# Decay stage of the gated linear attention: ScalarE work order and the engine for the end-decayed keys reworked

A Trainium2 kernel in raw Bass, reviewed for correctness before it was run.

## The reference

~~~python
import jax
import jax.numpy as jnp
from jax import lax
import numpy as np
D_MODEL = 1024
BATCH = 1
SEQ = 1024
DEPTH = 1
MIX_WIDTH = D_MODEL
GLA_WIDTH = MIX_WIDTH // 2
POOL_WIDTH = MIX_WIDTH - GLA_WIDTH
GLA_HEADS = 4
GLA_DV = GLA_WIDTH // GLA_HEADS
GLA_DK = GLA_DV // 2
GLA_KEY_WIDTH = GLA_HEADS * GLA_DK
GLA_GATE_RANK = 16
GLA_TAU = 16.0
GLA_CHUNK = 64
POOL_WINDOWS = (2, 4, 8, 16)
POOL_GROUPS = len(POOL_WINDOWS)
POOL_GROUP_WIDTH = POOL_WIDTH // POOL_GROUPS
PEER_HEADS = 8
PEER_NKEYS = 128
PEER_EXPERTS = PEER_NKEYS * PEER_NKEYS
PEER_QDIM = 256
PEER_HALF = PEER_QDIM // 2
PEER_TOPK = 16
PEER_TOKEN_BLOCK = 128
N_MOD = 6
EPS = 1e-6
IN_SIZES = (GLA_KEY_WIDTH, GLA_KEY_WIDTH, GLA_WIDTH, GLA_WIDTH, GLA_GATE_RANK, GLA_GATE_RANK, POOL_WIDTH)
IN_COLS = sum(IN_SIZES)
IN_SPLITS = tuple(int(s) for s in np.cumsum(IN_SIZES)[:-1])
kernel_name = "hybrid_gla_pool_peer_encoder_layer"
def rmsnorm(x, g):
    xf = x.astype(jnp.float32)
    y = xf * lax.rsqrt(jnp.mean(xf * xf, axis=-1, keepdims=True) + EPS)
    return (y * g.astype(jnp.float32)).astype(x.dtype)
def gla_chunked(q, k, v, log_a, strict):
    B, H, S, dk = q.shape
    dv = v.shape[-1]
    C = GLA_CHUNK
    n = S // C
    qc = q.reshape(B, H, n, C, dk).astype(jnp.float32)
    kc = k.reshape(B, H, n, C, dk).astype(jnp.float32)
    vc = v.reshape(B, H, n, C, dv).astype(jnp.float32)
    b = jnp.cumsum(log_a.reshape(B, H, n, C, dk), axis=3)
    b_last = b[:, :, :, -1:, :]
    q_dec = qc * jnp.exp(b)
    k_inv = kc * jnp.exp(-b)
    k_end = kc * jnp.exp(b_last - b)
    scores = jnp.einsum('bhnid,bhnjd->bhnij', q_dec, k_inv)
    mask = jnp.tril(jnp.ones((C, C), dtype=bool), k=-1 if strict else 0)
    scores = jnp.where(mask, scores, 0.0)
    o_intra = jnp.einsum('bhnij,bhnjv->bhniv', scores, vc)
    u = jnp.einsum('bhnjd,bhnjv->bhndv', k_end, vc)
    gamma = jnp.exp(b_last[:, :, :, 0, :])
    def step(state, inp):
        g_n, u_n = inp
        return g_n[..., None] * state + u_n, state
    init = jnp.zeros((B, H, dk, dv), jnp.float32)
    _, s_prev = lax.scan(step, init, (jnp.moveaxis(gamma, 2, 0), jnp.moveaxis(u, 2, 0)))
    s_prev = jnp.moveaxis(s_prev, 0, 2)
    o_inter = jnp.einsum('bhnid,bhndv->bhniv', q_dec, s_prev)
    return (o_intra + o_inter).reshape(B, H, S, dv)
def gla_group(q, k, v, r, af, ab, w_af, b_af, w_ab, b_ab, g_head):
    B, S, _ = q.shape
    def heads(t, d):
        return t.reshape(B, S, GLA_HEADS, d).transpose(0, 2, 1, 3)
    qh = heads(q, GLA_DK) * (GLA_DK ** -0.5)
    kh = heads(k, GLA_DK)
    vh = heads(v, GLA_DV)
    log_af = jax.nn.log_sigmoid((af @ w_af + b_af).astype(jnp.float32)) / GLA_TAU
    log_ab = jax.nn.log_sigmoid((ab @ w_ab + b_ab).astype(jnp.float32)) / GLA_TAU
    o_f = gla_chunked(qh, kh, vh, heads(log_af, GLA_DK), strict=False)
    o_b = jnp.flip(gla_chunked(jnp.flip(qh, 2), jnp.flip(kh, 2), jnp.flip(vh, 2),
                               jnp.flip(heads(log_ab, GLA_DK), 2), strict=True), 2)
    o = jnp.transpose(o_f + o_b, (0, 2, 1, 3)).astype(q.dtype)
    o = rmsnorm(o, g_head.reshape(GLA_HEADS, GLA_DV)).reshape(B, S, GLA_WIDTH)
    return o * jax.nn.silu(r)
def pool_group(p, w_pool, pool_scale):
    B, S, W = p.shape
    pf = p.astype(jnp.float32)
    cs = jnp.concatenate([jnp.zeros((B, 1, W), jnp.float32), jnp.cumsum(pf, axis=1)], axis=1)
    pos = jnp.arange(S)
    outs = []
    for gi, w in enumerate(POOL_WINDOWS):
        sl = slice(gi * POOL_GROUP_WIDTH, (gi + 1) * POOL_GROUP_WIDTH)
        lo = jnp.clip(pos - w // 2, 0, S)
        hi = jnp.clip(pos + w // 2, 0, S)
        seg = cs[:, :, sl]
        total = seg[:, hi] - seg[:, lo]
        count = (hi - lo).astype(jnp.float32)[None, :, None]
        outs.append(total / count - pf[:, :, sl])
    pooled = jnp.stack(outs, axis=2).astype(p.dtype)
    y = jnp.einsum('bsgc,gcd->bsgd', pooled, w_pool)
    return y.reshape(B, S, POOL_WIDTH) * pool_scale
def peer_ffn(h, w_q, sub_keys, u_tab, v_tab):
    B, S, D = h.shape
    T = B * S
    K = PEER_TOPK
    ht = h.reshape(T, D)
    q = (ht @ w_q).reshape(T, PEER_HEADS, 2, PEER_HALF)
    s = jnp.einsum('thpd,hpnd->thpn', q, sub_keys).astype(jnp.float32)
    vals, idx = lax.top_k(s, K)
    cand = vals[:, :, 0, :, None] + vals[:, :, 1, None, :]
    top_s, top_pos = lax.top_k(cand.reshape(T, PEER_HEADS, K * K), K)
    i1 = jnp.take_along_axis(idx[:, :, 0], top_pos // K, axis=-1)
    i2 = jnp.take_along_axis(idx[:, :, 1], top_pos % K, axis=-1)
    experts = (i1 * PEER_NKEYS + i2).reshape(T, PEER_HEADS * K)
    gates = jax.nn.softmax(top_s, axis=-1).reshape(T, PEER_HEADS * K)
    nb = T // PEER_TOKEN_BLOCK
    def block(args):
        xb, eb, gb = args
        a = jax.nn.gelu(jnp.einsum('td,ted->te', xb, u_tab[eb]), approximate=False)
        coeff = (gb * a.astype(jnp.float32)).astype(xb.dtype)
        return jnp.einsum('te,ted->td', coeff, v_tab[eb])
    y = lax.map(block, (ht.reshape(nb, PEER_TOKEN_BLOCK, D),
                        experts.reshape(nb, PEER_TOKEN_BLOCK, PEER_HEADS * K),
                        gates.reshape(nb, PEER_TOKEN_BLOCK, PEER_HEADS * K)))
    return y.reshape(B, S, D)
def setup_inputs(seed: int = 0) -> dict:
    key = jax.random.key(seed)
    ks = jax.random.split(key, 24)
    L, D = DEPTH, D_MODEL
    f32 = jnp.float32
    def nrm(k, shape, scale):
        return jax.random.normal(k, shape, f32) * scale
    def gain(k, shape):
        return 1.0 + 0.01 * jax.random.normal(k, shape, f32)
    return {
        "x": jax.random.normal(ks[0], (BATCH, SEQ, D), f32),
        "c": jax.random.normal(ks[1], (BATCH, D), f32),
        "w_mod": nrm(ks[2], (L, D, N_MOD * D), 0.5 * D ** -0.5),
        "b_mod": nrm(ks[3], (L, N_MOD * D), 0.01),
        "g_pre_mix": gain(ks[4], (L, D)),
        "g_post_mix": gain(ks[5], (L, D)),
        "w_in": nrm(ks[6], (L, D, IN_COLS), D ** -0.5),
        "w_alpha_f": nrm(ks[7], (L, GLA_GATE_RANK, GLA_KEY_WIDTH), GLA_GATE_RANK ** -0.5),
        "b_alpha_f": nrm(ks[8], (L, GLA_KEY_WIDTH), 0.01),
        "w_alpha_b": nrm(ks[9], (L, GLA_GATE_RANK, GLA_KEY_WIDTH), GLA_GATE_RANK ** -0.5),
        "b_alpha_b": nrm(ks[10], (L, GLA_KEY_WIDTH), 0.01),
        "g_gla_head": gain(ks[11], (L, GLA_WIDTH)),
        "w_pool": nrm(ks[12], (L, POOL_GROUPS, POOL_GROUP_WIDTH, POOL_GROUP_WIDTH), POOL_GROUP_WIDTH ** -0.5),
        "pool_scale": gain(ks[13], (L, POOL_WIDTH)),
        "w_out": nrm(ks[14], (L, MIX_WIDTH, D), MIX_WIDTH ** -0.5),
        "g_pre_ffn": gain(ks[15], (L, D)),
        "g_post_ffn": gain(ks[16], (L, D)),
        "w_peer_q": nrm(ks[17], (L, D, PEER_HEADS * PEER_QDIM), D ** -0.5),
        "peer_sub_keys": nrm(ks[18], (L, PEER_HEADS, 2, PEER_NKEYS, PEER_HALF), PEER_HALF ** -0.5),
        "peer_u": nrm(ks[19], (L, PEER_EXPERTS, D), D ** -0.5),
        "peer_v": nrm(ks[20], (L, PEER_EXPERTS, D), PEER_HEADS ** -0.5),
    }
def reference(x, c, w_mod, b_mod, g_pre_mix, g_post_mix, w_in, w_alpha_f, b_alpha_f, w_alpha_b, b_alpha_b,
              g_gla_head, w_pool, pool_scale, w_out, g_pre_ffn, g_post_ffn, w_peer_q, peer_sub_keys,
              peer_u, peer_v):
    cond = jax.nn.silu(c)
    for l in range(DEPTH):
        mod = cond @ w_mod[l] + b_mod[l]
        sh1, sc1, gt1, sh2, sc2, gt2 = [m[:, None, :] for m in jnp.split(mod, N_MOD, axis=-1)]
        h = rmsnorm(x, g_pre_mix[l]) * (1 + sc1) + sh1
        z = h @ w_in[l]
        q, k, v, r, af, ab, p = jnp.split(z, IN_SPLITS, axis=-1)
        o_gla = gla_group(q, k, v, r, af, ab, w_alpha_f[l], b_alpha_f[l], w_alpha_b[l], b_alpha_b[l],
                          g_gla_head[l])
        o_pool = pool_group(p, w_pool[l], pool_scale[l])
        mix = jnp.concatenate([o_gla.astype(x.dtype), o_pool.astype(x.dtype)], axis=-1) @ w_out[l]
        x = x + gt1 * rmsnorm(mix, g_post_mix[l])
        h2 = rmsnorm(x, g_pre_ffn[l]) * (1 + sc2) + sh2
        y = peer_ffn(h2, w_peer_q[l], peer_sub_keys[l], peer_u[l], peer_v[l])
        x = x + gt2 * rmsnorm(y, g_post_ffn[l])
    return x
_drawn_inputs = setup_inputs
def setup_inputs(seed=0):
    import zlib
    import numpy as np
    out = dict(_drawn_inputs(seed))
    spreads = {}
    factors = {'g_pre_mix': 2.835,
     'g_post_mix': 3.119,
     'b_alpha_f': 7.443,
     'b_alpha_b': 6.528,
     'g_gla_head': 4.303,
     'pool_scale': 3.539,
     'g_post_ffn': 8.0}
    for name, (base, spread) in spreads.items():
        noise = np.random.default_rng([zlib.crc32(name.encode()), seed]).standard_normal(out[name].shape)
        drawn = base * np.exp(spread * noise) if base else spread * noise
        out[name] = jnp.asarray(drawn.astype(out[name].dtype))
    for name, factor in factors.items():
        out[name] = (out[name] * factor).astype(out[name].dtype)
    return out
~~~

## The kernel before

This version passed the check below.

Parts that the change does not touch are left out, as marked.

~~~python
from contextlib import ExitStack
import numpy as np
import concourse.bass as bass
from concourse import mybir
F32 = mybir.dt.float32
F32R = mybir.dt.float32r
U32 = mybir.dt.uint32
ALU = mybir.AluOpType
ACT = mybir.ActivationFunctionType
AX = mybir.AxisListType.X
P = 128
D = 1024
S = 1024
KC = D // P
TT = S // P
HALF = 512
N_MOD = 6
EPS = 1e-6
GLA_HEADS, GLA_DK, GLA_DV = 4, 64, 128
PAIRS = GLA_HEADS // 2
CHUNK = 64
NCHUNK = S // CHUNK
TAU = 16.0
RANK = 16
WINDOWS = (2, 4, 8, 16)
PAD = WINDOWS[-1] // 2
HEADS, NKEYS, TOPK = 8, 128, 16
QTILES = 2 * HEADS
TOK = 16
GTOK = P // 2
BLOCK_STEPS = GTOK // TOK
STEPS = TT * HEADS
LOWEST = -3.0e38
VECS = [("b_mod", N_MOD * KC), ("g_pre_mix", KC), ("g_post_mix", KC), ("b_alpha_f", PAIRS),
        ("b_alpha_b", PAIRS), ("g_gla_head", GLA_HEADS), ("pool_scale", 4), ("g_pre_ffn", KC), ("g_post_ffn", KC)]
VCOL = {}
for _name, _n in VECS:
    VCOL[_name] = (sum(n for _, n in VCOL.values()), _n)
NVEC = sum(n for _, n in VECS)
MOD_TILES = N_MOD * KC
MOD_FIRST = 2 * KC
MOD_LOAD = 2
MOD_PER_PAIR = 5
QKRP = 12
# ... lines 45 to 59 left out
def layer(nc, t_in, out):
    g = Layer(nc, t_in, out)
    with ExitStack() as ctx:
        def sem(name):
            return ctx.enter_context(nc.semaphore(name))
        def small(name, shape, dt=F32):
            return ctx.enter_context(nc.sbuf_tensor(name, shape, dt))
        g.sem = sem
        g.x1_d = nc.dram_tensor("x1_d", (TT, P, D), F32, kind="Internal").ap()
        g.s_d = nc.dram_tensor("s_d", (TT * HEADS, P, 2, NKEYS), F32, kind="Internal").ap()
        g.act_d = nc.dram_tensor("act_d", (NKEYS, P, S), F32, kind="Internal").ap()
        g.gate_d = nc.dram_tensor("gate_d", (S // GTOK, P, NKEYS, GTOK), F32, kind="Internal").ap()
# ... lines 72 to 94 left out
        with nc.psum_tensor("mix0", [P, D], F32) as mix0, nc.psum_tensor("mix1", [P, D], F32) as mix1:
# ... lines 96 to 99 left out
        expert_sweep_2(g)
def modulate_transposed(g, tag, xn, hf, tp, scale, shift, sems, act, dve, pe):
    s_tp, s_hf, s_hi, s_lo = sems
    if pe is not None:
# ... lines 104 to 109 left out
    if act is not None:
        for k in range(KC):
# ... lines 112 to 114 left out
            act.activation(hf[k % 2][:], tp[k % 2][:], ACT.Identity, bias=shift[:, k:k + 1],
                           scale=scale[:, k:k + 1]).then_inc(s_hf, 1)
    if dve is not None:
        for k in range(KC):
# ... lines 119 to 122 left out
def mod_column(g, dve, col, w):
    return dve.scalar_tensor_tensor(w, w, 1.0, g.silu_row[:], ALU.mult, ALU.mult, accum_out=g.mod[:, bass.ds(col, 1)])
def modulation(g):
    nc, i, sem = g.nc, g.i, g.sem
# ... lines 127 to 144 left out
    with nc.psum_tensor("tp_a0", [P, S], F32) as tp0, nc.psum_tensor("tp_a1", [P, S], F32) as tp1, nc.Block() as block:
# ... lines 146 to 160 left out
        def _(act):
# ... lines 162 to 169 left out
            act.wait_ge(eps_ready, 1)
            act.activation(g.rstd[:, 0:TT], g.ssq[:, 0:TT], ACT.Sqrt, scale=1.0 / D, bias=g.eps[:]).then_inc(root_ready, 1)
            act.wait_ge(cols_ready, 1)
            modulate_transposed(g, "a", x, hf, tp, g.scale1, g.mod[:, 0:KC], sems, act, None, None)
# ... lines 174 to 177 left out
        def _(dve):
# ... lines 179 to 182 left out
            for t in range(TT):
                last = dve.tensor_scalar(x[:, t, :], x[:, t, :], g.rstd[:, t:t + 1], None, ALU.mult)
            last.then_inc(xn_ready, 1)
            dve.wait_ge(silu_ready, 1)
# ... lines 187 to 192 left out
            dve.drain()
            dve.scalar_tensor_tensor(g.scale1[:], g.mod[:, KC:2 * KC], 1.0, g.vec("g_pre_mix"), ALU.add, ALU.mult)\
               .then_inc(cols_ready, 1)
            for n in range(MOD_FIRST, early):
# ... lines 197 to 207 left out
def projections(g):
# ... lines 209 to 226 left out
    POOL_AT = {2: 0, 4: 1, 6: 2}
    ROWS_AT = {4: 0, 6: 1, 7: 2}
# ... lines 229 to 233 left out
    VP = KC * HALF // D
    LOADS = QKRP + 2 * 1 + VP
    with nc.psum_tensor("acc_b0", [P, S], F32) as acc0, nc.psum_tensor("acc_b1", [P, S], F32) as acc1, \
            nc.psum_tensor("rows", [P, HALF], F32) as rows, \
# ... lines 238 to 258 left out
        def _(act):
# ... lines 260 to 279 left out
            def pool_group_out(n):
                act.wait_ge(pool_mm, n + 1)
                act.activation(g.z[:, 8 + n, :], acc[0][:], ACT.Copy, scale=g.vec("pool_scale")[:, n:n + 1])\
                   .then_inc(pool_out, 1)
            for t in range(TT):
# ... lines 285 to 290 left out
        def _(dve):
# ... lines 292 to 312 left out
            dve.drain()
            dve.scalar_tensor_tensor(g.scale2[:], g.mod[:, 4 * KC:5 * KC], 1.0, g.vec("g_pre_ffn"), ALU.add, ALU.mult)
            dve.tensor_tensor(g.gate_cols[:, 0:KC], g.mod[:, 2 * KC:3 * KC], g.vec("g_post_mix"), ALU.mult)
            dve.tensor_tensor(g.gate_cols[:, KC:], g.mod[:, 5 * KC:6 * KC], g.vec("g_post_ffn"), ALU.mult)
            dve.drain()
            half = KC // 2
# ... lines 319 to 323 left out
            def pool_group(n, w):
# ... lines 325 to 332 left out
                    dve.tensor_tensor(dst[:, lo:hi], src[:, lo - left:hi - left], src[:, lo + right:hi + right], ALU.add)
                    src, dst, m = dst, src, 2 * m
                if n:
                    dve.wait_ge(pool_mm, n)
                dve.drain()
                body = src[:, PAD:PAD + S]
                dve.scalar_tensor_tensor(pooled[:], body, 1.0 / w, p, ALU.mult, ALU.subtract)
                for e in range(2):
                    cols = slice(0, PAD) if e == 0 else slice(S - PAD, S)
                    dve.tensor_tensor(edge_tmp[:, e * PAD:(e + 1) * PAD], src[:, PAD + cols.start:PAD + cols.stop],
                                      edges[:, n, e * PAD:(e + 1) * PAD], ALU.mult)
                dve.drain()
                for e in range(2):
                    cols = slice(0, PAD) if e == 0 else slice(S - PAD, S)
                    last = dve.tensor_tensor(pooled[:, cols], edge_tmp[:, e * PAD:(e + 1) * PAD], p[:, cols], ALU.subtract)
                last.then_inc(pooled_ready, 1)
                if n < 3:
                    dve.drain()
                    dve.memset(win[0][:, 0:PAD], 0.0)
                    dve.memset(win[0][:, PAD + S:width], 0.0)
            dve.wait_ge(tile_done, QKRP + 1)
            dve.wait_ge(tile_out, QKRP + 1)
            dve.memset(win[0][:], 0.0)
            dve.memset(win[1][:], 0.0)
            dve.wait_ge(pool_in, 32)
            for n, w in enumerate(WINDOWS):
                pool_group(n, w)
                if n:
                    gate_row(n - 1)
            gate_row(3)
        @block.tensor
        def _(pe):
            def make_rows(n):
                pe.wait_ge(spread_ready, n + 1)
                if n:
                    pe.wait_ge(rows_ready, n)
                for k in range(KC // 2):
                    last = pe.matmul(rows[:, k * P:(k + 1) * P], spread[:, k, :], g.ident, start=True, stop=True)
                last.then_inc(rows_ps, 1)
            def pool_product(n):
                pe.wait_ge(pooled_ready, n + 1)
                if n:
                    pe.wait_ge(pool_out, n)
                else:
                    pe.wait_ge(tile_out, QKRP + 1)
                for half in range(2):
                    cols = slice(half * HALF, (half + 1) * HALF)
                    last = pe.matmul(acc[0][:, cols], w_pool[:, n, :], pooled[:, cols], start=True, stop=True)
                last.then_inc(pool_mm, 1)
            with pe.Fori(0, QKRP // 2) as r:
                for s in range(2):
                    pe.wait_ge(lo_ready, 2 * r + s + 1)
                    tile_product(pe, acc[s], w_hi[s], w_lo[s], g.a_hi, g.a_lo).then_inc(tile_done, 1)
            pe.wait_ge(lo_ready, QKRP + 1)
            tile_product(pe, acc[0], w_hi[0], w_lo[0], g.a_hi, g.a_lo).then_inc(tile_done, 1)
            pe.wait_ge(lo_ready, QKRP + 1 + VP)
            pe.wait_ge(tile_out, QKRP)
            for t in range(TT):
                if t >= 2:
                    pe.wait_ge(v_out, t - 1)
                if t in POOL_AT:
                    pool_product(POOL_AT[t])
                if t in ROWS_AT:
                    make_rows(ROWS_AT[t])
                dst = acc[1][:, (t % 2) * HALF:(t % 2 + 1) * HALF]
                for k in range(KC):
                    ah, al = g.a_hi[:, k, t * P:(t + 1) * P], g.a_lo[:, k, t * P:(t + 1) * P]
                    pe.matmul(dst, ah, wv_hi[:, k, :], start=k == 0, stop=False)
                    pe.matmul(dst, ah, wv_lo[:, k, :], start=False, stop=False)
                    last = pe.matmul(dst, al, wv_hi[:, k, :], start=False, stop=k == KC - 1)
                last.then_inc(v_done, 1)
            pool_product(3)
            make_rows(3)
def decays(g):
    nc, i, sem = g.nc, g.i, g.sem
    reset = g.at("reset", 68, [P, S])
    la = g.at("la", 72, [P, PAIRS, S])
    prefix = g.at("prefix", 80, [P, PAIRS, S])
    tail = g.at("tail", 88, [P, PAIRS, S])
    e_q = g.at("e_q", 96, [P, PAIRS, S])
    e_inv = g.at("e_inv", 104, [P, PAIRS, S])
    e_end = g.at("e_end", 112, [P, PAIRS, S])
    g.q_dec = [g.at(f"q_dec{d}", (187, 144)[d], [P, PAIRS, S]) for d in range(2)]
    g.k_inv = [g.at(f"k_inv{d}", 128 + 24 * d, [P, PAIRS, S]) for d in range(2)]
    g.k_end = [g.at(f"k_end{d}", 136 + 24 * d, [P, PAIRS, S]) for d in range(2)]
    g.gamma = g.at("gamma", 168, [P, 2, PAIRS, NCHUNK])
    soft = [g.at(f"softplus{n}", 169 + 8 * n, [P, PAIRS, S]) for n in range(2)]
    w_alpha = g.at("w_alpha", 185, [P, GLA_HEADS * GLA_DK])
    consts_in, weights_in = sem("reset_in"), sem("small_w_in")
    logits, logit_out, ln_ready, scan_ready, tail_ready, exps_ready, k_end_done = (sem(n) for n in (
        "logits", "logit_out", "ln_ready", "scan_ready", "tail_ready", "exps_ready", "k_end_done"))
    with ExitStack() as banks:
        lps = [banks.enter_context(nc.psum_tensor(f"logit{n}", [P, S], F32)) for n in range(PAIRS)]
        block = banks.enter_context(nc.Block())
        flat = lambda a: a[:].rearrange("p a b -> p (a b)")
        chunks = lambda a, pair: a[:, pair, :].rearrange("p (n c) -> p n c", c=CHUNK)
        last_of = lambda a, pair: chunks(a, pair)[:, :, CHUNK - 1:CHUNK]
        @block.sync
        def _(sp):
            sp.dma_start(w_alpha[:], i["w_alpha"]).then_inc(weights_in, 16)
            sp.dma_start(reset[:], i["reset"]).then_inc(consts_in, 16)
        @block.tensor
        def _(pe):
            pe.wait_ge(weights_in, 16)
            for d in range(2):
                if d:
                    pe.wait_ge(logit_out, 1)
                rows = slice(64 * d, 64 * d + RANK)
                for pair in range(PAIRS):
                    for half in range(2):
                        cols = slice(half * HALF, (half + 1) * HALF)
                        last = pe.matmul(lps[pair][:, cols], w_alpha[rows, pair * P:(pair + 1) * P], g.za[rows, cols],
                                         start=True, stop=True)
                last.then_inc(logits, 1)
        @block.scalar
        def _(act):
            def softplus(d):
                act.wait_ge(logit_out, d + 1)
                if d:
                    act.wait_ge(scan_ready, d)
                act.activation(flat(soft[0]), flat(la), ACT.Abs)
                act.drain()
                act.activation(flat(soft[0]), flat(soft[0]), ACT.Exp, scale=-1.0)
                act.drain()
                act.activation(flat(soft[1]), flat(soft[0]), ACT.Ln, bias=1.0).then_inc(ln_ready, 1)
            softplus(0)
            for d in range(2):
                act.wait_ge(scan_ready, d + 1)
                for pair in range(PAIRS):
                    act.activation(g.gamma[:, d, pair, :], last_of(prefix, pair).squeeze(2), ACT.Exp, scale=1.0 / TAU)
                act.wait_ge(tail_ready, d + 1)
                b = prefix if d == 0 else e_end
                act.activation(flat(e_q), flat(b), ACT.Exp, scale=1.0 / TAU).then_inc(exps_ready, 1)
                act.activation(flat(e_inv), flat(b), ACT.Exp, scale=-1.0 / TAU).then_inc(exps_ready, 1)
                act.drain()
                act.activation(flat(e_end), flat(tail), ACT.Exp, scale=1.0 / TAU).then_inc(exps_ready, 1)
                if d == 0:
                    softplus(1)
        @block.gpsimd
        def _(pool):
            for d in range(2):
                k = g.z[:, 2:4, :].rearrange("p a b -> p (a b)")
                pool.wait_ge(exps_ready, 3 * d + 3)
                pool.tensor_tensor(flat(g.k_end[d]), k, flat(e_end), ALU.mult).then_inc(k_end_done, 1)
        @block.vector
        def _(dve):
            def logit(d):
                bias = g.vec("b_alpha_f" if d == 0 else "b_alpha_b")
                dve.wait_ge(logits, d + 1)
                for pair in range(PAIRS):
                    last = dve.tensor_scalar(la[:, pair, :], lps[pair][:], bias[:, pair:pair + 1], None, ALU.add)
                last.then_inc(logit_out, 1)
            logit(0)
            dve.wait_ge(consts_in, 16)
            for d in range(2):
                dve.wait_ge(logit_out, d + 1)
                dve.wait_ge(ln_ready, d + 1)
                dve.scalar_tensor_tensor(flat(la), flat(la), 0.0, flat(soft[1]), ALU.min, ALU.subtract)
                dve.drain()
                for pair in range(PAIRS):
                    last = dve.tensor_tensor_scan(prefix[:, pair, :], reset[:], la[:, pair, :], 0.0, ALU.mult, ALU.add)
                last.then_inc(scan_ready, 1)
                dve.drain()
                for pair in range(PAIRS):
                    total = last_of(prefix, pair).to_broadcast([P, NCHUNK, CHUNK])
                    if d == 0:
                        last = dve.tensor_tensor(chunks(tail, pair), total, chunks(prefix, pair), ALU.subtract)
                    else:
                        dve.tensor_tensor(tail[:, pair, :], prefix[:, pair, :], la[:, pair, :], ALU.subtract)
                        dve.wait_ge(k_end_done, 1)
                        dve.drain()
                        last = dve.tensor_tensor(chunks(e_end, pair), total, chunks(tail, pair), ALU.subtract)
                last.then_inc(tail_ready, 1)
                if d == 0:
                    logit(1)
                q, k = g.z[:, 0:2, :].rearrange("p a b -> p (a b)"), g.z[:, 2:4, :].rearrange("p a b -> p (a b)")
                dve.wait_ge(exps_ready, 3 * d + 1)
                dve.scalar_tensor_tensor(flat(g.q_dec[d]), q, GLA_DK ** -0.5, flat(e_q), ALU.mult, ALU.mult)
                dve.wait_ge(exps_ready, 3 * d + 2)
                dve.tensor_tensor(flat(g.k_inv[d]), k, flat(e_inv), ALU.mult)
                dve.drain()
def attention(g):
    nc, i, sem = g.nc, g.i, g.sem
    g.o = g.at("o", 0, [P, TT, GLA_HEADS * GLA_DV])
    k_tok = [g.at(f"k_tok{d}", 68 + 8 * d, [P, TT, PAIRS * P]) for d in range(2)]
    state = g.at("state", 84, [P, 2, PAIRS, NCHUNK, GLA_DV])
    scores = [g.at(f"scores{n}", 169 + 0.5 * n, [P, P]) for n in range(4)]
    kt_ps, kt_out, upd_ps, upd_done, sc_ps, sc_out, o_ps_done, o_out = (sem(n) for n in (
        "kt_ps", "kt_out", "upd_ps", "upd_done", "sc_ps", "sc_out", "o_done", "o_out"))
    o_ssq, o_root, o_rstd = sem("o_ssq"), sem("o_root"), sem("o_rstd")
    junk = g.at("junk_o", 172, [P, GLA_DV])
    g.wo_raw = [g.at(f"wo_raw{s}", kb, [P, D]) for s, kb in enumerate((48, 116, 120, 124))]
    g.wo_in = [sem(f"wo_in{s}") for s in range(WO_RING)]
    steps = NCHUNK - 1
    with ExitStack() as banks:
        bank = lambda name: banks.enter_context(nc.psum_tensor(name, [P, 4, P], F32))
        tr = [bank(f"tr{n}") for n in range(2)]
        upd = [[bank(f"upd{d}{n}") for n in range(2)] for d in range(2)]
        ops = upd
        sps = [bank(f"sps{n}") for n in range(2)]
        block = banks.enter_context(nc.Block())
        groups = [(d, pair, q) for d in range(2) for pair in range(PAIRS) for q in range(TT // 4)]
        chunk_at = lambda d, n: n if d == 0 else NCHUNK - 1 - n
        @block.sync
        def _(sp):
            for n in range(WO_RING):
                sp.dma_start(g.wo_raw[n][:], i["w_out"][:, MIX_ORDER[n], :]).then_inc(g.wo_in[n], 16)
        @block.tensor
        def _(pe):
            for n, (d, pair, q) in enumerate(groups):
                if n >= 2:
                    pe.wait_ge(kt_out, n - 1)
                for t in range(4):
                    cols = slice((4 * q + t) * P, (4 * q + t + 1) * P)
                    last = pe.transpose(tr[n % 2][:, t, :], g.k_end[d][:, pair, cols], g.ident)
                last.then_inc(kt_ps, 1)
            pe.wait_ge(kt_out, len(groups))
            for n in range(steps):
                if n >= 2:
                    pe.wait_ge(upd_done, n - 1)
                for d in range(2):
                    c = chunk_at(d, n)
                    rows = slice(CHUNK * (c % 2), CHUNK * (c % 2) + CHUNK)
                    for pair in range(PAIRS):
                        for h in range(2):
                            head = 2 * pair + h
                            last = pe.matmul(upd[d][n % 2][h * GLA_DK:(h + 1) * GLA_DK, pair, :],
                                             k_tok[d][rows, c // 2, pair * P + h * GLA_DK:pair * P + (h + 1) * GLA_DK],
                                             g.v[rows, c // 2, head * GLA_DV:(head + 1) * GLA_DV], start=True, stop=True)
                last.then_inc(upd_ps, 1)
            def score(n):
                t, head = n // GLA_HEADS, n % GLA_HEADS
                pair, keys = head // 2, slice(GLA_DK * (head % 2), GLA_DK * (head % 2 + 1))
                cols = slice(t * P, (t + 1) * P)
                if n >= 2:
                    pe.wait_ge(sc_out, n - 1)
                for d in range(2):
                    last = pe.matmul(sps[n % 2][:, d, :], g.k_inv[d][keys, pair, cols], g.q_dec[d][keys, pair, cols],
                                     start=True, stop=True)
                last.then_inc(sc_ps, 1)
            score(0)
            for n in range(TT * GLA_HEADS):
                t, head = n // GLA_HEADS, n % GLA_HEADS
                pair, keys = head // 2, slice(GLA_DK * (head % 2), GLA_DK * (head % 2 + 1))
                if n + 1 < TT * GLA_HEADS:
                    score(n + 1)
                pe.wait_ge(sc_out, n + 1)
                if head == 0 and t >= 2:
                    pe.wait_ge(o_out, t - 1)
                if n == 0:
                    pe.wait_ge(upd_done, steps)
                cols = slice(head * GLA_DV, (head + 1) * GLA_DV)
                dst = ops[t % 2][head % 2][:, pair, :]
                pe.matmul(dst, scores[n % 4][:], g.v[:, t, cols], start=True, stop=False)
                for half in range(2):
                    c = 2 * t + half
                    rows = slice(CHUNK * half, CHUNK * (half + 1))
                    for d in range(2):
                        last = pe.matmul(dst[rows, :], g.q_dec[d][keys, pair, c * CHUNK:(c + 1) * CHUNK],
                                         state[keys, d, pair, c, :], start=False, stop=d == 1)
                if head == GLA_HEADS - 1:
                    last.then_inc(o_ps_done, 1)
        @block.vector
        def _(dve):
            for n, (d, pair, q) in enumerate(groups):
                dve.wait_ge(kt_ps, n + 1)
                dve.tensor_copy(k_tok[d][:, 4 * q:4 * q + 4, pair * P:(pair + 1) * P], tr[n % 2][:]).then_inc(kt_out, 1)
            for n in range(4):
                dve.memset(scores[n][:], 0.0)
            for d in range(2):
                dve.memset(state[:, d, :, chunk_at(d, 0), :], 0.0)
            dve.drain()
            for n in range(steps):
                dve.wait_ge(upd_ps, n + 1)
                for d in range(2):
                    c, nxt = chunk_at(d, n), chunk_at(d, n + 1)
                    for pair in range(PAIRS):
                        last = dve.scalar_tensor_tensor(state[:, d, pair, nxt, :], state[:, d, pair, c, :],
                                                        g.gamma[:, d, pair, c:c + 1], upd[d][n % 2][:, pair, :],
                                                        ALU.mult, ALU.add)
                last.then_inc(upd_done, 1)
                dve.drain()
            def invert(t):
                dve.wait_ge(o_root, t + 1)
                cols = slice(t * GLA_HEADS, (t + 1) * GLA_HEADS)
                dve.reciprocal(g.rstd[:, cols], g.rstd[:, cols]).then_inc(o_rstd, 1)
            for n in range(TT * GLA_HEADS):
                if n > 4 and n % 4 == 3:
                    invert(n // 4 - 1)
                dve.wait_ge(sc_ps, n + 1)
                dve.copy_predicated(scores[n % 4][:], g.mask_f.bitcast(U32), sps[n % 2][:, 0, :])
                dve.drain()
                dve.copy_predicated(scores[n % 4][:], g.mask_b.bitcast(U32), sps[n % 2][:, 1, :]).then_inc(sc_out, 1)
            invert(TT - 1)
        @block.scalar
        def _(act):
            for t in range(TT):
                act.wait_ge(o_ps_done, t + 1)
                for head in range(GLA_HEADS):
                    n = t * GLA_HEADS + head
                    if n:
                        act.wait_ge(o_ssq, n)
                    act.activation(junk[:], ops[t % 2][head % 2][:, head // 2, :], ACT.Square,
                                   accum_out=g.ssq[:, n:n + 1]).then_inc(o_ssq, 1)
                act.wait_ge(o_ssq, (t + 1) * GLA_HEADS)
                cols = slice(t * GLA_HEADS, (t + 1) * GLA_HEADS)
                act.activation(g.rstd[:, cols], g.ssq[:, cols], ACT.Sqrt, scale=1.0 / GLA_DV, bias=g.eps[:]).then_inc(o_root, 1)
                act.wait_ge(o_rstd, t + 1)
                for head in range(GLA_HEADS):
                    n = t * GLA_HEADS + head
                    last = act.activation(g.o[:, t, head * GLA_DV:(head + 1) * GLA_DV], ops[t % 2][head % 2][:, head // 2, :],
                                          ACT.Copy, scale=g.rstd[:, n:n + 1])
                last.then_inc(o_out, 1)
MIX_ORDER = (4, 5, 6, 7, 0, 1, 2, 3)
WO_RING = 4
def mix_out(g):
# ... lines 649 to 667 left out
    with ExitStack() as banks:
        otp = [banks.enter_context(nc.psum_tensor(f"otp{n}", [P, KC, P], F32)) for n in range(2)]
        mps = g.mps
        block = banks.enter_context(nc.Block())
        flat = lambda a: a[:].rearrange("p a b -> p (a b)")
        @block.sync
        def _(sp):
# ... lines 675 to 694 left out
        @block.gpsimd
        def _(pool):
            for n in range(KC - GLA_HEADS):
                k = MIX_ORDER[n]
                pool.wait_ge(m_hi_ready, n + 1)
                split_lo(pool, m_lo[:, k, :], g.z[:, 4 + k, :], m_hi[:, k, :]).then_inc(pooled_lo, 1)
        @block.scalar
        def _(act):
# ... lines 703 to 708 left out
            def modulate(t):
# ... lines 710 to 712 left out
                for k in range(KC):
                    last = act.activation(hf[t % 2][:, k, :], otp[t % 2][:, k, :], ACT.Identity,
                                          bias=g.mod[:, 3 * KC + k:3 * KC + k + 1], scale=g.scale2[:, k:k + 1])
                last.then_inc(hf_ready, 1)
                act.wait_ge(hf_ready, t + 1)
                split_hi(act, g.a_hi[:, :, t * P:(t + 1) * P], hf[t % 2][:]).then_inc(a_hi_ready, 1)
            for t in range(TT):
                act.wait_ge(mixed, t + 1)
                act.activation(junk[:], mps[t % 2][:], ACT.Square, accum_out=g.ssq[:, 2 * t:2 * t + 1]).then_inc(act_self, 1)
                act.wait_ge(act_self, 2 * t + 1)
                act.activation(g.rstd[:, 2 * t:2 * t + 1], g.ssq[:, 2 * t:2 * t + 1], ACT.Sqrt, scale=1.0 / D,
                               bias=g.eps[:]).then_inc(mix_root, 1)
                act.wait_ge(x1_ready, t + 1)
                act.activation(junk[:], xt[t % 2][:], ACT.Square, accum_out=g.ssq[:, 2 * t + 1:2 * t + 2]).then_inc(act_self, 1)
                act.wait_ge(act_self, 2 * t + 2)
                act.activation(g.rstd[:, 2 * t + 1:2 * t + 2], g.ssq[:, 2 * t + 1:2 * t + 2], ACT.Sqrt, scale=1.0 / D,
                               bias=g.eps[:]).then_inc(x1_root, 1)
                if t:
# ... lines 731 to 735 left out
        def _(dve):
            for k in range(GLA_HEADS):
                dve.wait_ge(ot_ps, k + 1)
                dve.scalar_tensor_tensor(mf[k][:], flat(otp[k % 2]), g.vec("g_gla_head")[:, k:k + 1], g.z[:, 4 + k, :],
                                         ALU.mult, ALU.mult).then_inc(mf_ready, 1)
            for n, k in enumerate(MIX_ORDER):
                dve.wait_ge(wo_hi_ready, n + 1)
# ... lines 743 to 750 left out
            for t in range(TT):
# ... lines 752 to 754 left out
                dve.scalar_tensor_tensor(junk_v[:], mps[t % 2][:], g.rstd[:, 2 * t:2 * t + 1], g.gate_rows[:, 0, :],
                                         ALU.mult, ALU.mult)
                dve.drain()
                dve.wait_ge(xt_in[t % 2], 16 * (t // 2 + 1))
# ... lines 759 to 762 left out
                if t >= 2:
                    dve.wait_ge(xt_ps, t - 1)
                dve.tensor_scalar(xn[t % 2][:], xt[t % 2][:], g.rstd[:, 2 * t + 1:2 * t + 2], None, ALU.mult)\
                   .then_inc(xn_done, 1)
                if t:
# ... lines 768 to 846 left out
def topk_head(g, dve, h, topk_done):
    flat = lambda a: a.rearrange("p a b -> p (a b)")
    for p in range(2):
        dve.max(g.vals[:, p, 0:8], g.s_work[:, p, :])
# ... lines 851 to 862 left out
    dve.drain()
    cand, rest = flat(g.cand[:]), flat(g.cand_rest[:])
    dve.max(g.tops[:, 0:8], cand)
    dve.drain()
# ... lines 867 to 880 left out
    dve.drain()
    dve.tensor_tensor(g.match[:], g.match[:], g.idx[:].unsqueeze(2).to_broadcast(full), ALU.mult)
    dve.drain()
    dve.tensor_reduce(g.chosen[:, :, bass.ds(h, 1), :].rearrange("p a b c -> p a (b c)") if isinstance(h, int) else
                      g.chosen[:, :, bass.ds(h, 1), :], g.match[:], AX, ALU.add).then_inc(topk_done, 1)
def finish_topk(g, dve, n, shifted, exps, slots_ready):
# ... lines 887 to 893 left out
    dve.drain()
    dve.tensor_tensor(g.gates[:], g.gates[:], g.norm[:].unsqueeze(2).to_broadcast([P, HEADS, TOPK]), ALU.mult)\
       .then_inc(slots_ready, 1)
def retrieval_scores(g):
    nc, i, sem = g.nc, g.i, g.sem
    raw, w_hi, w_lo, raw_in, hi_ready, lo_ready = g.wq_raw, g.wq_hi, g.wq_lo, g.wq_in, g.wq_hi_ready, g.wq_lo_ready
    q = [g.at(f"q{s}", 4 * s, [P, S]) for s in range(2)]
    keys = g.at("keys", 8, [P, QTILES, NKEYS])
    stage = [g.at(f"stage{s}", 16 + 4 * s, [P, TT, NKEYS]) for s in range(2)]
    topk_buffers(g)
# ... lines 904 to 915 left out
    with ExitStack() as banks:
        acc = g.mps
        sps = [banks.enter_context(nc.psum_tensor(f"s_ps{n}", [P, TT, NKEYS], F32)) for n in range(2)]
        block = banks.enter_context(nc.Block())
        @block.sync
        def _(sp):
            sp.dma_start(keys[:], i["keys"]).then_inc(keys_in, 16)
            for s in range(2):
                sp.dma_start(g.u_raw[s][:], i["u"][s]).then_inc(g.u_in[s], 16)
# ... lines 925 to 977 left out
        def _(pe):
# ... lines 979 to 981 left out
            def score(n, s):
                pe.wait_ge(q_out, n + 1)
                for t in range(TT):
                    last = pe.matmul(sps[s][:, t, :], q[s][:, t * P:(t + 1) * P], keys[:, bass.ds(n, 1), :],
                                     start=True, stop=True)
                last.then_inc(s_done, 1)
# ... lines 988 to 1001 left out
ROUNDS = S // HALF
RT = TT // ROUNDS
RING = 4
GROUP = 4
UNROLL = 2 * GROUP
# ... lines 1007 to 1019 left out
def expert_sweep_1(g):
# ... lines 1021 to 1035 left out
    BANKS = 4
    PER = TOK // 2 // BANKS
    BANK_ORDER = [*range(1, BANKS), 0]
    with ExitStack() as banks:
        acc = [banks.enter_context(nc.psum_tensor(f"acc_u{n}", [P, S], F32)) for n in range(2)]
        gps_all = banks.enter_context(nc.psum_tensor("gate_ps", [P, TOK // 2, 2, NKEYS], F32))
# ... lines 1042 to 1093 left out
        @block.gpsimd
        def _(pool):
            def step(j, h, half, b, topk, more, switch, opening=False):
                for u in range(2):
                    pool.wait_ge(eq_ready, 2 * b + u + 1)
                    for part in (1, 0):
                        gate = g.slots[:, 2 + part, bass.ds(h * TOK + u * TOK // 2, TOK // 2)]
                        last = pool.tensor_tensor(onehot_2[u][:, :, part, :], onehot_2[u][:, :, 0, :].bitcast(F32),
                                                  gate.unsqueeze(2).to_broadcast([P, TOK // 2, NKEYS]), ALU.mult)
                    last.then_inc(onehot_ready, 1)
            run(pool, step)
        @block.scalar
        def _(act):
# ... lines 1107 to 1109 left out
            act.wait_ge(g.shifted, 1)
            act.activation(g.gates[:], g.gates[:], ACT.Exp).then_inc(g.exps, 1)
            def step(j, h, half, b, topk, more, switch, opening=False):
                for s in range(2):
# ... lines 1114 to 1122 left out
                    if switch and s == 0:
                        act.wait_ge(g.shifted, j + 2)
                        act.activation(g.gates[:], g.gates[:], ACT.Exp).then_inc(g.exps, 1)
            run(act, step)
        @block.vector
# ... lines 1128 to 1179 left out
        def _(pe):
            flat = lambda a: a.rearrange("p a b -> p (a b)")
            def transpose_slots():
                for n, src in enumerate((flat(g.chosen[:, 0]), flat(g.chosen[:, 1]), flat(g.gates[:]))):
                    last = pe.transpose(gps[0][:, n // 2, n % 2, :], src, g.ident)
                last.then_inc(slots_ps, 1)
# ... lines 1186 to 1205 left out
def expert_sweep_2(g):
    nc, i, sem = g.nc, g.i, g.sem
    N = NKEYS
# ... lines 1209 to 1222 left out
    with ExitStack() as banks:
        yps = [banks.enter_context(nc.psum_tensor(f"y_ps{n}", [P, D], F32)) for n in range(RT)]
# ... lines 1225 to 1248 left out
        @block.gpsimd
        def _(pool):
            pool.wait_ge(x1_in, 16)
            for r in range(ROUNDS):
                for t in range(RT):
                    pool.wait_ge(y_scaled, r * RT + t + 1)
                    pool.tensor_tensor(y[:, t, :], y[:, t, :], x1[:, r * RT + t, :], ALU.add).then_inc(out_ready, 1)
                    store(pool, r, t)
            pool.wait_ge(out_stored, TT * 16)
        @block.scalar
        def _(act):
# ... lines 1260 to 1266 left out
            def finish(r, t):
# ... lines 1268 to 1275 left out
                act.wait_ge(y_ssq, n + 1)
                act.activation(g.rstd[:, n:n + 1], g.ssq[:, n:n + 1], ACT.Sqrt, scale=1.0 / D, bias=g.eps[:]).then_inc(y_root, 1)
            for r in range(ROUNDS):
                base = r * N
# ... lines 1280 to 1290 left out
        def _(dve):
            def prepare(m, s, turn, gate_turn):
# ... lines 1293 to 1296 left out
                dve.tensor_tensor(cf[s % 2][:].rearrange("p (j t) -> p j t", t=GTOK), gates,
                                  at[s % RING][:].rearrange("p (j t) -> p j t", t=GTOK), ALU.mult).then_inc(cf_r, 1)
                dve.wait_ge(vhi_r, m + 1)
                split_lo(dve, v_lo[s % 2][:], v_raw[s % RING][:], v_hi[s % 2][:]).then_inc(vlo_r, 1)
                dve.wait_ge(chi_r, m + 1)
                split_lo(dve, c_lo[s % 2][:], cf[s % 2][:], c_hi[s % 2][:]).then_inc(clo_r, 1)
            def finish(r, t):
# ... lines 1304 to 1307 left out
                dve.scalar_tensor_tensor(y[:, t, :], y[:, t, :], g.rstd[:, n:n + 1], g.gate_rows[:, 1, :],
                                         ALU.mult, ALU.mult).then_inc(y_scaled, 1)
            for r in range(ROUNDS):
                base = r * N
# ... lines 1312 to 1350 left out
def lay_out(a):
# ... lines 1352 to 1370 left out
    return {
# ... lines 1372 to 1384 left out
        "w_q": tiles(one["w_peer_q"], QTILES),
        "keys": f(one["peer_sub_keys"].reshape(QTILES, NKEYS, P).transpose(2, 0, 1)),
        "u": f(one["peer_u"].reshape(NKEYS, NKEYS, KC, P).transpose(1, 3, 2, 0).reshape(NKEYS, P, KC * P)),
        "v": f(one["peer_v"].reshape(NKEYS, NKEYS, D).transpose(1, 0, 2)),
    }
def kernel(**inputs):
# ... lines 1391 to 1394 left out
    t_in = {n[3:]: nc.dram_tensor(n, a.shape, F32, kind="ExternalInput").ap() for n, a in arrays.items()}
    out = nc.dram_tensor("out", (S, D), F32, kind="ExternalOutput").ap()
# ... lines 1397 to 1400 left out
~~~

## The change

The change shortens the critical path through `decays`. The backward direction's softplus is issued on ScalarE ahead of the forward `e_end` exponential, so VectorE gets its `ln_ready` for the second direction sooner. GpSimd keeps the forward `k_end` product, which overlaps with VectorE work. The backward product, which comes last with nothing left to overlap, moves to the faster VectorE, and the trailing drain in the loop goes away.

~~~diff
--- before.py
+++ after.py
@@ -464,17 +464,16 @@
                 b = prefix if d == 0 else e_end
                 act.activation(flat(e_q), flat(b), ACT.Exp, scale=1.0 / TAU).then_inc(exps_ready, 1)
                 act.activation(flat(e_inv), flat(b), ACT.Exp, scale=-1.0 / TAU).then_inc(exps_ready, 1)
                 act.drain()
-                act.activation(flat(e_end), flat(tail), ACT.Exp, scale=1.0 / TAU).then_inc(exps_ready, 1)
                 if d == 0:
                     softplus(1)
+                act.activation(flat(e_end), flat(tail), ACT.Exp, scale=1.0 / TAU).then_inc(exps_ready, 1)
         @block.gpsimd
         def _(pool):
-            for d in range(2):
-                k = g.z[:, 2:4, :].rearrange("p a b -> p (a b)")
-                pool.wait_ge(exps_ready, 3 * d + 3)
-                pool.tensor_tensor(flat(g.k_end[d]), k, flat(e_end), ALU.mult).then_inc(k_end_done, 1)
+            pool.wait_ge(exps_ready, 3)
+            keys = g.z[:, 2:4, :].rearrange("p a b -> p (a b)")
+            pool.tensor_tensor(flat(g.k_end[0]), keys, flat(e_end), ALU.mult).then_inc(k_end_done, 1)
         @block.vector
         def _(dve):
             def logit(d):
                 bias = g.vec("b_alpha_f" if d == 0 else "b_alpha_b")
@@ -509,9 +508,10 @@
                 dve.wait_ge(exps_ready, 3 * d + 1)
                 dve.scalar_tensor_tensor(flat(g.q_dec[d]), q, GLA_DK ** -0.5, flat(e_q), ALU.mult, ALU.mult)
                 dve.wait_ge(exps_ready, 3 * d + 2)
                 dve.tensor_tensor(flat(g.k_inv[d]), k, flat(e_inv), ALU.mult)
-                dve.drain()
+            dve.wait_ge(exps_ready, 6)
+            dve.tensor_tensor(flat(g.k_end[1]), k, flat(e_end), ALU.mult)
 def attention(g):
     nc, i, sem = g.nc, g.i, g.sem
     g.o = g.at("o", 0, [P, TT, GLA_HEADS * GLA_DV])
     k_tok = [g.at(f"k_tok{d}", 68 + 8 * d, [P, TT, PAIRS * P]) for d in range(2)]
~~~

## The check

The check is the build for the chip, then a run in the instruction-level simulator with its race detector on. The run must end, and the outputs must be finite and agree with the reference within bounds. The ways it can end:

A. it passes
B. a data race: two accesses to the same memory (SBUF, PSUM or DRAM) that nothing orders, a PSUM bank conflict among them
C. a semaphore race: a wait that different increments can meet, or an increment or clear that is not ordered with a wait and can change what the wait sees
D. deadlock or hang: instructions wait on each other for ever, whether the build finds the cycle, the simulator stops, or the run times out
E. NaN or inf turns up in an output or on the way
F. wrong values: finite, but they differ from the reference by more than the check allows
G. a read of memory that was never written or still holds another tile's data, or an access out of bounds
H. the build refuses the kernel: no space, an operand or instruction that the hardware rules do not allow, or a check of the builder such as low-precision accumulation
I. the chip stops the program with an error

## The review, before the run

**`tail` (least trust).** There is one `tail` buffer for both directions. For d=0, VectorE writes it and increments `tail_ready` to 1. ScalarE reads it in `act.activation(flat(e_end), flat(tail), ACT.Exp, ...)`. For d=1, VectorE overwrites it with `dve.tensor_tensor(tail[:, pair, :], prefix[:, pair, :], la[:, pair, :], ALU.subtract)`.

Before the change, the d=0 read came ahead of `softplus(1)` on ScalarE. VectorE's `dve.wait_ge(ln_ready, 2)` therefore also covered that read, with two drains in between. Now the `Ln` that raises `ln_ready` to 2 is issued before the read.

The waits VectorE passes from the end of d=0 up to its d=1 write of `tail[:, 0, :]` are these:
- `exps_ready` ≥ 1 and ≥ 2, raised by `e_q` and `e_inv`, both ahead of the read;
- `logit_out` ≥ 2, its own increment;
- `ln_ready` ≥ 2, raised by the `Ln`, now ahead of the read.

None of them implies the third `exps_ready` increment. The wait that would, `dve.wait_ge(k_end_done, 1)` (GpSimd waits for `exps_ready` 3 first), stands one line after the `tail` write in the pair loop. It protects pair 1 of `tail` and both pairs of `e_end`, but not pair 0 of `tail`. VectorE drains do not order ScalarE.

In time, the `Exp` over 2048 columns takes about 1.9 µs, plus about 2.7 µs if a table switch falls before it. VectorE first runs a 2048-column `scalar_tensor_tensor` (about 2.3 µs) and two 1024-column scans. The values may well come out right, but only by luck of timing. A detector that follows semaphores has an unordered read and write of `tail[:, 0, :]`.

**`e_end`.** The d=0 exponential, GpSimd's read and VectorE's d=1 overwrite are ordered by `exps_ready` 3 and `k_end_done` 1. In d=1 ScalarE reads it as `b` after `tail_ready` 2, drains, and overwrites it. VectorE then reads it after `exps_ready` 6. Safe.

**`prefix`.** ScalarE's d=0 reads for `gamma`, `e_q` and `e_inv` still precede `softplus(1)`, so the d=1 scan is ordered by `ln_ready` 2. Safe.

**`la`, `soft`.** `logit(1)` writes `la` after the d=0 scan has drained, and `softplus(1)` waits for `logit_out` 2. `soft[1]` is rewritten only after `scan_ready` 1, which comes after the drained VectorE read. Safe.

**Removed loop drain.** After d=0, the drain behind the `la` update still completes the reads of `e_q` and `e_inv` before `tail_ready` reaches 2. The `la` read itself is guarded by `logit_out`. After d=1, the new product reads only `g.z` and `e_end`, so it does not depend on `k_inv[1]`.

**Counts.** `exps_ready` gets three increments per direction, all from ScalarE in order: 1, 2, 3, then 4, 5, 6. Waits are 1, 2, 4, 5 and 6 on VectorE and 3 on GpSimd. `k_end_done` reaches 1 and its only threshold is 1. No wait can be met by the wrong increment.

**Deadlock.** ScalarE in `softplus(1)` needs `logit_out` 2 and `scan_ready` 1, which VectorE and TensorE reach without the d=0 `e_end`. VectorE's `k_end_done` wait needs GpSimd, which needs ScalarE's third increment, which follows `softplus(1)`. There is no cycle.

**Block end.** `k_end[1]` is read by `attention` on TensorE without a semaphore. The old GpSimd product also relied on the block boundary, since nobody waited for `k_end_done` 2. A last VectorE write without a drain is the same pattern.

**Shapes, space, numerics.** `k` still names `g.z[:, 2:4, :]` flattened after the loop, and both products have 2048 columns. No buffer moves, and the arithmetic is the same.

Chances: A 6%, B 88%, C 1%, D 1%, E 0.5%, F 2%, G 0.5%, H 0.5%, I 0.5%.

Forecast: B.

## The result

The version failed with a data race.

~~~text
RaceCondition: Single-core race (core 0)
WRITE(tail_1067) without proper synchronization with prior op READ(tail_1067) which is Activation instruction #72, but this WRITE is only synchronized with Activation instructions through #71.
Prior Instruction I-1120 : ACT Activation out=[dt.float32@e_end_1070_set:[[2048, 128], [1, 2048]]] in=[dt.float32@tail_1067_set:[[2048, 128], [1, 2048]], 0, 0.0625, 0] func=ActivationFunctionType.Exp  update:S[exps_ready]++1
Current Instruction I-1162 : DVE TensorTensor out=[dt.float32@tail_1067_set:[[2048, 128], [1, 1024]]] in=[dt.float32@prefix_1066_set:[[2048, 128], [1, 1024]], dt.float32@la_1065_set:[[2048, 128], [1, 1024]]] op=AluOpType.subtract 
~~~

## The repair

A later version passed the same check. Against the failing version:

~~~diff
--- before.py
+++ after.py
@@ -491,30 +491,32 @@
                 for pair in range(PAIRS):
                     last = dve.tensor_tensor_scan(prefix[:, pair, :], reset[:], la[:, pair, :], 0.0, ALU.mult, ALU.add)
                 last.then_inc(scan_ready, 1)
                 dve.drain()
                 for pair in range(PAIRS):
                     total = last_of(prefix, pair).to_broadcast([P, NCHUNK, CHUNK])
                     if d == 0:
                         last = dve.tensor_tensor(chunks(tail, pair), total, chunks(prefix, pair), ALU.subtract)
                     else:
+                        dve.wait_ge(exps_ready, 3)
                         dve.tensor_tensor(tail[:, pair, :], prefix[:, pair, :], la[:, pair, :], ALU.subtract)
                         dve.wait_ge(k_end_done, 1)
                         dve.drain()
                         last = dve.tensor_tensor(chunks(e_end, pair), total, chunks(tail, pair), ALU.subtract)
                 last.then_inc(tail_ready, 1)
                 if d == 0:
                     logit(1)
                 q, k = g.z[:, 0:2, :].rearrange("p a b -> p (a b)"), g.z[:, 2:4, :].rearrange("p a b -> p (a b)")
                 dve.wait_ge(exps_ready, 3 * d + 1)
                 dve.scalar_tensor_tensor(flat(g.q_dec[d]), q, GLA_DK ** -0.5, flat(e_q), ALU.mult, ALU.mult)
                 dve.wait_ge(exps_ready, 3 * d + 2)
                 dve.tensor_tensor(flat(g.k_inv[d]), k, flat(e_inv), ALU.mult)
+                dve.drain()
             dve.wait_ge(exps_ready, 6)
             dve.tensor_tensor(flat(g.k_end[1]), k, flat(e_end), ALU.mult)
 def attention(g):
     nc, i, sem = g.nc, g.i, g.sem
     g.o = g.at("o", 0, [P, TT, GLA_HEADS * GLA_DV])
     k_tok = [g.at(f"k_tok{d}", 68 + 8 * d, [P, TT, PAIRS * P]) for d in range(2)]
     state = g.at("state", 84, [P, 2, PAIRS, NCHUNK, GLA_DV])
     scores = [g.at(f"scores{n}", 169 + 0.5 * n, [P, P]) for n in range(4)]
     kt_ps, kt_out, upd_ps, upd_done, sc_ps, sc_out, o_ps_done, o_out = (sem(n) for n in (
~~~

## Which parts matter

Each of these was run through the same check:

- only the part of the repair at lines 500 to 500 (from `dve.tensor_tensor(tail[:, pair, :], prefix[:, pair, :], la[:, pair, :]`) of the failing version: passed the check
- only the part of the repair at lines 512 to 512 (from `dve.wait_ge(exps_ready, 6)`) of the failing version: failed with a data race, as before

## Why

**The fault.** `decays` keeps one `tail` buffer for both directions. In the trip with d=0, VectorE fills it and raises `tail_ready` to 1. ScalarE then reads all 2048 columns in `act.activation(flat(e_end), flat(tail), ACT.Exp, scale=1.0 / TAU)`. In the trip with d=1, VectorE overwrites it with `dve.tensor_tensor(tail[:, pair, :], prefix[:, pair, :], la[:, pair, :], ALU.subtract)`.

Before the change, ScalarE issued that read first and `softplus(1)` after it. The `Ln` at the end of `softplus(1)` raises `ln_ready` to 2. VectorE's `dve.wait_ge(ln_ready, d + 1)` in the second trip therefore also proved that the read was finished. No line said so; the protection came from ScalarE's issue order.

The change swaps the two. ScalarE now issues `e_q`, `e_inv`, the drain, `softplus(1)`, and only then the `e_end` exponential. The `Ln` no longer stands behind the read.

**How the message comes about.** The write in the message takes `prefix` and `la` and covers 1024 columns, so it belongs to the `else` branch, which runs only for d=1. The read carries `update:S[exps_ready]++1` and the scale 0.0625, which is 1/16. It must be the d=0 read, because the d=1 read waits for `tail_ready` 2, which is raised after the write.

Before the write for pair 0, VectorE has passed `exps_ready` 2 at most, together with `ln_ready` 2. The third `exps_ready` increment belongs to the `e_end` exponential, and no wait that VectorE has passed implies it. In ScalarE's order the activation just before that exponential is the `Ln`. This agrees with "only synchronized with Activation instructions through #71" against a read that is #72.

The wait that does imply the read is `dve.wait_ge(k_end_done, 1)`, since GpSimd first waits for `exps_ready` 3. It stands one line below the write. It comes in time for pair 1 of `tail` and for both pairs of `e_end`, but not for pair 0 of `tail`.

**The repair.** The line `dve.wait_ge(exps_ready, 3)` before the write removes the fault. Alone, it passed the check. It is a cure and not a silencing: the increment is attached to the activation that reads `tail`, so the write cannot start until that read has completed.

The threshold is unambiguous. ScalarE makes increments 4 to 6 only after `scan_ready` 2, and all three also need `tail_ready` 2, which VectorE raises after this write. On the second pass of the pair loop the wait is already met.

The restored `dve.drain()` at the end of the loop has nothing to do with the fault. Alone, it left the same data race. A VectorE drain says nothing about ScalarE's progress.

**What is not settled.** Moving `dve.wait_ge(k_end_done, 1)` above the `tail` write should also order the two, at the cost of waiting for GpSimd's product first; not run. No run shows wrong values from this race, and no timing shows what the reordering gained or what the new wait costs.

## On a chip

It is a real hazard on a chip: the Trainium skill's architecture page says the engines run in parallel and that unsynchronised access to the same memory is a real hazard, so an early write would put backward-direction values into the forward `e_end` and so into `k_end[0]`. By the code, VectorE has one 2048-column operation and two scans to finish after `ln_ready` 2 before it writes, so the read may often win; nothing shown measures that.

## The review in hindsight

The review was right, and it named the buffer, the pair and both instructions. The deciding step was to list the waits VectorE passes before its d=1 write of `tail`, and to ask of each whether its increment comes before or after the moved read. It found that the wait that would help stands "one line after the `tail` write in the pair loop". It also judged the removed drain unrelated, which both runs of parts bear out.

One small gap: the list of waits leaves out `dve.wait_ge(logits, d + 1)` inside `logit(1)`. That semaphore is raised by TensorE after `logit_out` 1, so it does not imply the ScalarE read and the conclusion stands. A list meant to be complete should still have it.

## What to carry to other kernels

When instructions on one engine are reordered, look at every semaphore that the moved work has crossed: a wait elsewhere may have been protecting a buffer only because the increment used to come after a read. For each buffer used again in the next trip, find, for each other engine that reads it, the wait that implies its last read (for the writing engine's own reads, a wait or an explicit drain), and check that it stands above the first write of every sub-block and not only above later ones. A drain on the writing engine does not replace that wait for another engine's read; here the drain alone still failed.
